# A change to a kernel

A Trainium2 kernel in raw Bass. Each change is traced through the code before it is run; then its result is given, and at the end why.

## The inputs

From the reference program:

~~~python
D_MODEL = 1024
BATCH = 1
SEQ = 1024
DEPTH = 2
DEC_BATCH = 8
DEC_SEQ = 16
PAST_LEN = 1024
CHUNK = 64
Q_BLOCK = 128
N_EVEN = (DEPTH + 1) // 2
N_ODD = DEPTH // 2
DN_ALPHA = (2.0 * DEPTH) ** 0.25
DN_BETA = (8.0 * DEPTH) ** -0.25
LN_EPS = 1e-5
NORM_EPS = 1e-6
ROPE_THETA = 500000.0
MLA_HEADS = 8
MLA_Q_LORA = 256
MLA_KV_LORA = 256
MLA_NOPE = 64
MLA_ROPE = 32
MLA_V = 64
MLA_SCALE = (MLA_NOPE + MLA_ROPE) ** -0.5
RET_HEADS = 8
RET_DK = 64
RET_DV = 64
RET_THETA = 10000.0
GLA_HEADS = 4
GLA_DK = 64
GLA_DV = 128
GLA_LOW_RANK = 16
GLA_GATE_NORM = 16.0
SWA_HEADS = 8
SWA_KV_HEADS = 2
SWA_GROUP = SWA_HEADS // SWA_KV_HEADS
SWA_HD = 64
WINDOW = 128
WINDOW_CHUNKS = WINDOW // CHUNK
SWA_ROT = SWA_HD // 4
SWA_SCALE = SWA_HD ** -0.5
D_FF = 2816
CONV_W = 3
EVEN_SIZES = (MLA_Q_LORA, MLA_KV_LORA, MLA_ROPE, RET_HEADS * RET_DK, RET_HEADS * RET_DK, RET_HEADS * RET_DV, RET_HEADS * RET_DV)
IN_EVEN = sum(EVEN_SIZES)
IN_ODD = sum(ODD_SIZES)
~~~

The reference program's inputs, by name, type and shape:

~~~text
x_prompt: float32 [1, 1024, 1024]
x_sample: float32 [8, 16, 1024]
cache_mla_ckv: float32 [1, 8, 1024, 256]
cache_mla_kpe: float32 [1, 8, 1024, 32]
state_ret: float32 [1, 8, 8, 64, 64]
state_gla: float32 [1, 8, 4, 64, 128]
cache_swa_k: float32 [1, 8, 128, 2, 64]
cache_swa_v: float32 [1, 8, 128, 2, 64]
state_ffn_conv: float32 [2, 8, 2, 5632]
w_in_even: float32 [1, 1024, 2592]
mla_q_norm: float32 [1, 256]
mla_w_uq: float32 [1, 256, 768]
mla_kv_norm: float32 [1, 256]
mla_w_ukv: float32 [1, 256, 1024]
ret_norm: float32 [1, 512]
w_out_even: float32 [1, 1024, 1024]
w_in_odd: float32 [1, 1024, 2320]
gla_w_a2: float32 [1, 16, 256]
gla_b_a: float32 [1, 256]
gla_norm: float32 [1, 512]
swa_sinks: float32 [1, 8]
w_out_odd: float32 [1, 1024, 1024]
ffn_w_up: float32 [2, 1024, 5632]
ffn_conv_w: float32 [2, 3, 5632]
ffn_conv_b: float32 [2, 5632]
ffn_w_down: float32 [2, 2816, 1024]
ln_mix_g: float32 [2, 1024]
ln_mix_b: float32 [2, 1024]
ln_ffn_g: float32 [2, 1024]
ln_ffn_b: float32 [2, 1024]
~~~

## The kernel

This version passes the check below. Parts that the changes do not touch are left out, as marked.

~~~python
from contextlib import contextmanager
import numpy as np
import concourse.bass as bass
from concourse import mybir
F = mybir.dt.float32
R = mybir.dt.float32r
ACT = mybir.ActivationFunctionType
ALU = mybir.AluOpType
AX = mybir.AxisListType
P = 128
D = 1024
KD = D // P
SEQ = 1024
TP = SEQ // P
NT = TP + 1
TOK = NT * P
# ... lines 17 to 21 left out
NORM_EPS = 1e-6
# ... lines 23 to 28 left out
GRP = 384
UW = 2 + SEQ + NB * (2 + ST)
US = 2 + SEQ
class Chain:
    def __init__(self, eng, sem):
        self.eng, self.sem, self.done, self.n, self.i, self.per = eng, sem, 0, 0, None, 0
    def __call__(self, ins):
        self.n += 1
        ins.then_inc(self.sem, 1)
        self.eng.wait_ge(self.sem, self.done + self.n + (0 if self.i is None else self.i * self.per))
    @contextmanager
    def loop(self, count, per):
# ... lines 41 to 44 left out
        assert self.n == per, (str(self.sem), "links in a turn:", self.n)
        self.done, self.n, self.i = self.done + count * per, 0, None
class Ctx:
    def __init__(self, nc, A):
        self.nc, self.A = nc, A
    def sb(self, name, shape, dt=F):
        return self.nc.alloc_sbuf_tensor(name, shape, dt)
    def sem(self, name):
        return self.nc.alloc_semaphore(name=name)
def one(ap, i):
    return ap[bass.ds(i, 1)].squeeze(0)
class Split:
    def __init__(self, c, name, n, width, src, ring=4):
        self.c, self.n, self.width, self.src, self.ring = c, n, width, src, ring
        self.raw = c.sb(name + "_raw", [P, ring, width])
        self.hi = c.sb(name + "_hi", [P, n, width], R)
        self.lo = c.sb(name + "_lo", [P, n, width], R)
        self.ld = [c.sem(f"{name}_loaded{s}") for s in range(ring)]
        self.w_hi = c.sem(name + "_hi_done")
        self.w_split = [c.sem(f"{name}_split_{e}") for e in ("pool", "dve")]
    def load(self, sp, i=0):
        for k in range(self.n):
            sp.wait_ge(self.w_split[k % 2], i * (self.n // 2) + k // 2 + 1)
            sp.dma_start(self.raw[:, k % self.ring, :], self.src(i, k)).then_inc(self.ld[k % self.ring], 16)
    def make_hi(self, act, i=0, ks=None):
        for k in ks or range(self.n):
            act.wait_ge(self.ld[k % self.ring], i * (self.n // self.ring) * 16 + (k // self.ring + 1) * 16)
            self.c.nc.scalar.activation(self.hi[:, k, :], self.raw[:, k % self.ring, :], ACT.Copy).then_inc(self.w_hi, 1)
    def free_slots(self, pool):
        for split in self.w_split:
            pool.sem_inc(split, self.ring // 2)
    def make_lo(self, eng, ops, half, i=0):
        for k in range(half, self.n, 2):
            eng.wait_ge(self.w_hi, i * self.n + k + 1)
            ops.tensor_tensor(self.lo[:, k, :], self.raw[:, k % self.ring, :],
                              self.hi[:, k, :].bitcast(F), ALU.subtract).then_inc(self.w_split[half], 1)
    def wait(self, pe, k, i=0):
        pe.wait_ge(self.w_split[k % 2], i * (self.n // 2) + k // 2 + 1 + self.ring // 2)
def mm3(nc, out, a, b, first, last):
    nc.tensor.matmul(out, a[0], b[0], start=first, stop=False)
    nc.tensor.matmul(out, a[0], b[1], start=False, stop=False)
    return nc.tensor.matmul(out, a[1], b[0], start=False, stop=last)
def project_tile(c, pe, w, t, out, cols, i=0):
    for k in range(KD):
        if t == 0:
            w.wait(pe, k, i)
        xs = slice(t * P, (t + 1) * P)
# ... lines 92 to 209 stand in the diff
def phase_mla_prompt(c, M):
    nc, A, PS = c.nc, c.A, c.PS
    V = c.sb("mla_v", [P, TP, 512])
    QH = c.sb("mla_qT", [P, 2, TOK])
    KTb = c.sb("mla_kTb", [P, SEQ])
    KT = (M.KT, KTb)
    wq = c.sb("mla_wq", [P, 2, 2, P])
    wk = c.sb("mla_wk", [P, 2, 2, NOPE])
    wkT = c.sb("mla_wkT", [NOPE, 2, 256])
    tmp = c.sb("rope_tmp", [P, GRP])
    Pb = c.sb("mla_p", [P, 2, D])
    PTs = c.sb("mla_pT", [P, 2, TP, P])
    mx, nm, rs, ri = (c.sb("mla_" + s, [P, 4]) for s in ("mx", "nm", "rs", "ri"))
    names = ("wv_loaded", "wA_loaded", "wB_loaded", "v_projected", "v_ready", "projected", "chunk_act", "chunk_dve", "key_rope",
             "abs_projected", "abs_ready", "scored", "max_ready", "exp_done", "transposed", "pT_dve", "pT_act", "pv_done", "o_written", "dve")
    (wvl, wla, wlb, vp, vr, prj, ca, cd, kcp, ap_, ar, sc, nms, ex, tr, ptd, pta, pv, ow, dch) = (c.sem("mla_" + s) for s in names)
# ... lines 226 to 229 left out
    def tok(i):
        return slice(i * P, (i + 1) * P)
# ... lines 232 to 235 left out
    with nc.Block() as block:
        @block.gpsimd
        def _(pool):
            pool.sem_inc(ap_, 2)
            pool.sem_inc(ow, 1)
        @block.sync
        def _(sp):
            sp.dma_start(M.wuv[:], A["w_uv"]).then_inc(wvl, 16)
            sp.dma_start(M.rows[:], A["mla_rows"]).then_inc(wvl, 16)
            with sp.Fori(0, MLA_H // 2) as r:
                for x in range(2):
                    h = 2 * r + x
                    sp.wait_ge(ap_, h + 1)
                    sp.dma_start(wq[:, x], one(A["w_uq"], h)).then_inc(wl[x], 16)
                    sp.dma_start(wk[:, x], one(A["w_uk"], h)).then_inc(wl[x], 16)
                    sp.dma_start(wkT[:, x], one(A["w_ukT"], h)).then_inc(wl[x], 16)
        @block.tensor
        def _(pe):
            pe.wait_ge(wvl, 32)
            for t in range(TP):
                if t >= 2:
                    pe.wait_ge(vr, t - 1)
                for s in range(2):
                    last = nc.tensor.matmul(PS[:, t % 2, :], M.latT[:, 2 + s, tok(t)], M.wuv[:, s, :], start=s == 0, stop=s == 1)
                last.then_inc(vp, 1)
            pe.wait_ge(vr, TP)
            with pe.Fori(0, MLA_H // 2) as r:
                def project(x, n):
# ... lines 264 to 273 left out
                    last.then_inc(prj, 1)
# ... lines 275 to 294 left out
                def evacuated(u):
# ... lines 296 to 298 left out
                def transposes(u):
                    pe.wait_ge(ex, U * r + u + 1)
                    if u:
                        evacuated(u - 1)
                    for b in range(u % TP + 1):
                        last = nc.tensor.transpose(PS[:, 4 + b // 4, tok(b % 4)], Pb[:, u % 2, tok(b)], c.ident[:])
                    last.then_inc(tr, 1)
# ... lines 306 to 335 left out
        def _(act):
            for t in range(TP):
                act.wait_ge(vp, t + 1)
                nc.scalar.activation(V[:, t, :], PS[:, t % 2, :], ACT.Copy).then_inc(vr, 1)
            with act.Fori(0, MLA_H // 2) as r:
                def chunk(x, n):
                    g = CHUNKS[n]
                    act.wait_ge(prj, 10 * r + 5 * x + n + 1)
# ... lines 344 to 348 left out
                def absorbed(x):
                    act.wait_ge(ap_, 2 * r + x + 3)
                    nc.scalar.activation(M.qabs[:, :, bass.ds(2 * r + x, 1), :].squeeze(2),
                                         PS[:, 7 if x else 5, 0:256].rearrange("p (s n) -> p s n", s=2), ACT.Copy).then_inc(ar, 1)
                def softmax(u):
                    if u >= 2:
                        act.wait_ge(tr, U * r + u - 1)
# ... lines 356 to 362 left out
                for u in range(U):
# ... lines 364 to 370 left out
                    if i >= 4:
                        act.wait_ge(tr, U * r + u + 1)
                        nc.scalar.activation(PTs[:, u % 2, 4:i + 1, :], PS[:, 5, 0:(i - 3) * P].rearrange("p (b n) -> p b n", n=P),
                                             ACT.Copy).then_inc(pta, 1)
        @block.vector
        def _(dve):
            link = Chain(dve, dch)
            nc.vector.tensor_copy(KTb[64:96, :], M.KT[64:96, 0:SEQ]).then_inc(kcp, 1)
            with link.loop(MLA_H // 2, 78) as r:
                def chunk(x, n):
                    g = CHUNKS[n]
                    dve.wait_ge(prj, 10 * r + 5 * x + n + 1)
                    xs = slice(g * GRP, (g + 1) * GRP)
# ... lines 384 to 387 left out
                    dve.sem_inc(cd, 1)
                    if g == 2:
                        link(nc.vector.tensor_copy(M.qpe[64:96, bass.ds(2 * r + x, 1), :].squeeze(1), QH[64:96, x, TP * P:]))
                def largest(u):
                    dve.wait_ge(sc, U * r + u + 1)
                    link(softmax_max(nc, dve, link, mx[:, u % 4:u % 4 + 1], nm[:, u % 4:u % 4 + 1], scored(u), MLA_SCALE))
                    dve.sem_inc(nms, 1)
                def finish(u):
# ... lines 396 to 400 left out
                    dve.sem_inc(ow, 1)
# ... lines 402 to 404 left out
                for u in range(U):
# ... lines 406 to 410 left out
                    dve.wait_ge(tr, U * r + u + 1)
# ... lines 412 to 415 left out
def phase_mla_sample(c, M):
    nc, A, PS = c.nc, c.A, c.PS
# ... lines 418 to 430 left out
    (kl0, kl1, ol_, vl, qd, sc, nms, ex, tr, pt, pv, orr, otr, otd, uv, dch) = (c.sem("ms_" + s) for s in names)
    rcd = c.sem("ms_reciprocal")
    kl = (kl0, kl1)
    scored = PS[:, 0:3, :].rearrange("p b n -> p (b n)")[:, 0:NK * P]
    def ge(eng, sem, v):
        if not isinstance(v, int) or v > 0:
            eng.wait_ge(sem, v)
# ... lines 438 to 447 left out
    with nc.Block() as block:
        @block.gpsimd
        def _(pool):
            for started in (otr, otd):
                pool.sem_inc(started, 1)
            pool.dma_start(ckv[:], A["c_ckv"][0]).then_inc(vl, 16)
            with pool.Fori(0, NB - 1) as b:
                pool.wait_ge(pv, b + 1)
                pool.dma_start(ckv[:], one(A["c_ckv"], b + 1)).then_inc(vl, 16)
        @block.sync
        def _(sp):
            sp.dma_start(M.KT[96:97, 0:NB * P], A["mla_own"]).then_inc(ol_, 16)
            def load(b, s):
                sp.dma_start(ckvT[:, s], one(A["c_ckvT"], b)).then_inc(kl[s], 16)
                sp.dma_start(kpeT[s][64:96, 0:PAST], one(A["c_kpeT"], b)).then_inc(kl[s], 16)
            load(0, 0)
            load(1, 1)
            with sp.Fori(0, NB // 2 - 1) as r:
                for s in range(2):
                    sp.wait_ge(sc, 2 * r + s + 1)
                    load(2 * r + 2 + s, s)
        @block.tensor
        def _(pe):
            def step(b, s, now, last1, last2):
# ... lines 472 to 490 left out
                if last1:
# ... lines 492 to 494 left out
                    last.then_inc(tr, 1)
# ... lines 496 to 509 left out
        def _(act):
            def step(b, s, now, last1, last2):
                if now:
                    act.wait_ge(nms, b + 1)
                    nc.scalar.activation(Pb[:, s, :], scored, ACT.Exp, bias=nm[:, s:s + 1], scale=MLA_SCALE, accum_out=rs[:, s:s + 1]).then_inc(ex, 1)
                if last1:
                    act.wait_ge(tr, b)
                    nc.scalar.activation(PTs[:, 1 - s, 4:NK, :], PS[:, 4:6, :].rearrange("p b n -> p (b n)")[:, 0:(NK - 4) * P]
                                         .rearrange("p (b n) -> p b n", n=P), ACT.Copy).then_inc(pt, 1)
                if last2:
                    act.wait_ge(otr, b)
                    for q in range(2):
                        last = nc.scalar.activation(olT[:, q, :, bass.ds((b - 2) * ST, ST)],
                                                    PS[:, 7, q * P:(q + 1) * P].rearrange("p (h t) -> p h t", h=MLA_H), ACT.Copy)
                    last.then_inc(otd, 1)
            slots(act, step)
        @block.vector
        def _(dve):
# ... lines 528 to 533 left out
            def step(b, s, now, last1, last2):
                if now:
                    dve.wait_ge(sc, b + 1)
                    nc.vector.tensor_reduce(out=mx[:, s:s + 1], in_=scored, axis=AX.X, op=ALU.max).then_inc(dch, 1)
                    dve.wait_ge(dch, b + 1)
# ... lines 539 to 546 left out
                if last1:
                    dve.wait_ge(tr, b)
# ... lines 549 to 556 left out
def phase_linear(c, ret, G=None):
    nc, A, PS = c.nc, c.A, c.PS
# ... lines 559 to 571 left out
    S = c.sb(tag + "_state", [DK, 3, P])
# ... lines 573 to 577 left out
    squares = c.sb(tag + "_squares", [P, NT * P])
    st = c.sb(tag + "_stat", [P, NT * HH])
    nrm = c.sb(tag + "_normw", [P, 512])
# ... lines 581 to 592 left out
    (cl, prj, cu, qkr, vgr, tr, qkT, sc, ptr, kv, sr, pv, orr, sti, sto, td, vmr, s0l, outs, s1r, dch, ach, qz, s0u, scr, out1) = (c.sem(f"{tag}_{s}") for s in names)
# ... lines 594 to 597 left out
    with nc.Block() as block:
        @block.sync
        def _(sp):
            w.load(sp, 0)
            sp.dma_start(nrm[:], A[tag + "_norm"].partition_broadcast(P)).then_inc(cl, 16)
# ... lines 603 to 609 left out
            for i in range(TURNS):
# ... lines 611 to 621 left out
                if ret:
                    for h in range(2):
                        sp.dma_start(A["o_ret_p"][2 * i + h], S[64 * h:64 * h + 64, TP % 3, 64 * h:64 * h + 64]).then_inc(outs, 16)
                else:
                    sp.dma_start(A["o_gla_p"][i], S[:, TP % 3, :]).then_inc(outs, 16)
# ... lines 627 to 633 left out
            sp.wait_ge(outs, 16 * HH * TURNS)
# ... lines 635 to 653 left out
        def _(pe):
            def project(n):
                i, t = n // NT, n % NT
                xs = slice(t * P, (t + 1) * P)
# ... lines 658 to 667 left out
                last.then_inc(prj, 1)
            def transposes(n):
                pe.wait_ge(qkr, n + 1)
                if n:
                    pe.wait_ge(qkT, n)
                for q in range(HH):
                    last = nc.tensor.transpose(PS[:, 2, q * P:(q + 1) * P], qk[:, n % 3, q * P:(q + 1) * P], c.ident[:])
                last.then_inc(tr, 1)
# ... lines 676 to 726 left out
        def _(act):
            def make_hi(i, ks):
                for k in ks:
                    if i:
                        if k < KD - 1:
                            act.wait_ge(cu, (KD - 1) * (i - 1) + k + 1)
                        else:
                            act.wait_ge(prj, 9 * i)
                    w.make_hi(act, i, (k,))
# ... lines 736 to 776 left out
        def _(dve):
            link = Chain(dve, dch)
            hs = lambda ap: ap.unsqueeze(1).broadcast_to([P, 4, ap.shape[-1]])
            def make_lo(i, ks):
                for k in ks:
                    dve.wait_ge(w.w_hi, i * KD + k + 1)
                    nc.vector.tensor_tensor(w.lo[:, k, :], w.raw[:, k % w.ring, :], w.hi[:, k, :].bitcast(F),
                                            ALU.subtract).then_inc(w.w_split[1], 1)
# ... lines 785 to 884 left out
def phase_gates(c, G):
    nc, A, PS = c.nc, c.A, c.PS
# ... lines 887 to 892 left out
    (cl, prj, gr, on, lg, gt, su, srd, dn, dch, ach, _) = (c.sem("gate_" + s) for s in names)
    with nc.Block() as block:
        @block.sync
        def _(sp):
            sp.dma_start(wa[:], A["w_a2b"]).then_inc(cl, 16)
            w.load(sp)
            sp.wait_ge(cl, 16)
        @block.gpsimd
        def _(pool):
            w.free_slots(pool)
            w.make_lo(pool, nc.gpsimd, 0)
            nc.gpsimd.memset(gaT[:], 1.0).then_inc(on, 1)
        @block.tensor
        def _(pe):
            for q in range(3):
                xs = slice(q * GRP, (q + 1) * GRP)
# ... lines 909 to 954 left out
        def _(dve):
            link = Chain(dve, dch)
            w.make_lo(dve, nc.vector, 1)
            dve.wait_ge(lg, 1)
            dve.wait_ge(ach, 1)
            gf = g[:].rearrange("p t n -> p (t n)")
            af = a[:].rearrange("p t n -> p (t n)")
            link(nc.vector.tensor_scalar(gf, lgp, 0.0, None, ALU.min))
            dve.wait_ge(ach, 3)
            link(nc.vector.tensor_tensor(gf, gf, af, ALU.subtract))
            nc.vector.tensor_scalar(gf, gf, 1.0 / 16.0, None, ALU.mult).then_inc(gt, 1)
            dve.wait_ge(su, 1)
            nc.vector.tensor_scalar(af, lgp, -80.0, 80.0, ALU.max, ALU.min).then_inc(dn, 1)
def phase_swa(c):
    nc, A, PS = c.nc, c.A, c.PS
# ... lines 970 to 988 left out
    (cl, chl, prj, qkr, vr, tr, qkT, sc, nms, ex, ptt, ptr, pta, pv, ow, outs, dch, cpy, ko) = (c.sem("swa_" + s) for s in names)
# ... lines 990 to 995 left out
    with nc.Block() as block:
        @block.sync
        def _(sp):
            w.load(sp)
            sp.dma_start(tab[:], A["swa_tab"]).then_inc(cl, 16)
            sp.dma_start(sk[:], A["sinks"].partition_broadcast(P)).then_inc(cl, 16)
            sp.dma_start(QT[HD:HD + 8].rearrange("p s h n -> p (s h n)"), A["swa_q_rows"]).then_inc(cl, 16)
            sp.dma_start(KT[HD:HD + 8, :], A["swa_k_rows"]).then_inc(cl, 16)
            sp.dma_start(cK[HD:HD + 8, :], A["swa_c_rows"]).then_inc(cl, 16)
            for n in ("k", "v"):
                sp.dma_start(A[f"o_swa_{n}_old"], A[f"c_swa_{n}_old"]).then_inc(cpy, 16)
            with sp.Fori(0, 2) as i:
                sp.wait_ge(pv, UN * i + 1)
                sp.dma_start(cK[0:HD, :], one(A["c_swa_kT"], i)).then_inc(chl, 16)
                sp.dma_start(cV[:], one(A["c_swa_v"], i)).then_inc(chl, 16)
            sp.wait_ge(outs, 64 + 1)
            sp.wait_ge(cpy, 32)
        @block.gpsimd
        def _(pool):
            for started in (pv, qkT, ow, prj, outs):
                pool.sem_inc(started, 1)
            w.free_slots(pool)
            w.make_lo(pool, nc.gpsimd, 0)
        @block.tensor
        def _(pe):
            with pe.Fori(0, 2) as i:
                def project(t):
                    xs = slice(t * P, (t + 1) * P)
# ... lines 1024 to 1029 left out
                def transposes(t):
                    pe.wait_ge(qkr, 9 * i + t + 1)
                    pe.wait_ge(qkT, 9 * i + t + 1)
                    for q in range(2):
                        nc.tensor.transpose(PS[:, 2, q * P:(q + 1) * P], qk[:, t % 3, q * P:(q + 1) * P], c.ident[:])
                    last = nc.tensor.transpose(PS[0:64, 3, 0:P], qk[:, t % 3, 256:320], c.ident[:])
                    last.then_inc(tr, 1)
# ... lines 1037 to 1115 left out
        def _(act):
            w.make_hi(act)
            with act.Fori(0, 2) as i:
# ... lines 1119 to 1131 left out
                for s in range(SLOTS):
# ... lines 1133 to 1147 left out
                    if s == FIRST:
# ... lines 1149 to 1151 left out
                        act.dma_start(one(A["o_swa_v"], i), v[:, TP - 1:NT, :]).then_inc(outs, 16)
                    if 0 <= s - FIRST - 1 < 4:
                        n = TP + s - FIRST - 1
                        act.wait_ge(ptt, UN * i + n + 1)
                        nc.scalar.activation(PTs[:, n % 2, 4:NK, :], PS[:, 4:6, :].rearrange("p b n -> p (b n)")[:, 0:(NK - 4) * P]
                                             .rearrange("p (b n) -> p b n", n=P), ACT.Copy).then_inc(pta, 1)
        @block.vector
        def _(dve):
# ... lines 1160 to 1162 left out
            with link.loop(2, 104) as i:
                hs = lambda ap: ap.unsqueeze(1).broadcast_to([P, 5, ap.shape[-1]])
                def rotate(t):
# ... lines 1166 to 1173 left out
                    dve.sem_inc(qkr, 1)
                    if t >= TP - 1:
                        if t == TP - 1:
                            dve.wait_ge(outs, 32 * i + 1)
                        link(nc.vector.tensor_copy(kro[:, t - TP + 1, :], qk[:, t % 3, 256:320]))
                        dve.sem_inc(ko, 1)
                def attend(n):
# ... lines 1181 to 1195 left out
                    dve.sem_inc(nms, 1)
# ... lines 1197 to 1203 left out
                def write_out(n):
# ... lines 1205 to 1212 left out
                    dve.sem_inc(ow, 1)
# ... lines 1214 to 1228 left out
class Norm:
    def __init__(self, c, tag, gain, bias):
# ... lines 1231 to 1236 left out
        self.ep, self.var, self.std, self.rs, self.nd, self.gd, self.xr = (c.sem(tag + s) for s in names)
    def set_eps(self, dve):
        self.nc.vector.memset(self.eps[:], LN_EPS).then_inc(self.ep, 1)
    def stats(self, dve, link, t):
# ... lines 1241 to 1245 left out
        dve.sem_inc(self.var, 1)
    def root(self, act, t):
        if t == 0:
            act.wait_ge(self.ep, 1)
        act.wait_ge(self.var, t + 1)
        v = self.mv[:, t % 2, 1:2]
        self.nc.scalar.activation(v, v, ACT.Sqrt, bias=self.eps[:]).then_inc(self.std, 1)
    def rstd(self, dve, link, t):
# ... lines 1254 to 1257 left out
        dve.sem_inc(self.rs, 1)
    def normalise(self, act, t):
        act.wait_ge(self.rs, t + 1)
        x = self.c.XM[:, t, :]
        self.nc.scalar.activation(x, x, ACT.Identity, bias=self.nb[:, t % 2:t % 2 + 1], scale=self.mv[:, t % 2, 1:2]).then_inc(self.nd, 1)
    def scale(self, pool, t):
        pool.wait_ge(self.nd, t + 1)
        x = self.c.XM[:, t, :]
        self.nc.gpsimd.tensor_tensor(x, x, self.gain, ALU.mult).then_inc(self.gd, 1)
    def add_bias(self, dve, t):
        dve.wait_ge(self.gd, t + 1)
        x = self.c.XM[:, t, :]
        self.nc.vector.tensor_tensor(x, x, self.bias, ALU.add).then_inc(self.xr, 1)
def phase_mix_out(c, layer):
    nc, A, PS = c.nc, c.A, c.PS
# ... lines 1273 to 1275 left out
    norm = Norm(c, tag, gb[:, 0, :], gb[:, 1, :])
# ... lines 1277 to 1280 left out
    (gl, xl, xu, mt, mh, ml, om, xt, xh, xlo, dch) = (c.sem(tag + s) for s in names)
    xl = (xl, c.sem(tag + "x_loaded1"))
    resid = A["x_in"] if layer == 0 else A["x1"]
    flat = lambda a, b: PS[:, a:b, :].rearrange("p b n -> p (b n)")
    with nc.Block() as block:
        @block.sync
        def _(sp):
            w.load(sp)
            for t in range(NT):
                if t < 2:
                    sp.wait_ge(w.w_split[t], 6)
                if t >= 2:
                    sp.wait_ge(xu, t - 1)
                sp.dma_start(xin[:, t % 2, :], resid[t]).then_inc(xl[t % 2], 16)
                if t == 1:
                    for half, n in enumerate(("ln_mix_g", "ln_mix_b")):
                        w.wait(sp, 6 + half)
                        sp.dma_start(gb[:, half, :], A[n][layer].partition_broadcast(P)).then_inc(gl, 16)
        @block.gpsimd
        def _(pool):
            w.free_slots(pool)
            w.make_lo(pool, nc.gpsimd, 0)
            pool.wait_ge(gl, 32)
            for t in range(NT):
                norm.scale(pool, t)
        @block.tensor
        def _(pe):
# ... lines 1308 to 1313 left out
            def x_t(t):
                pe.wait_ge(norm.xr, t + 1)
                if t:
                    pe.wait_ge(xlo, t)
# ... lines 1318 to 1340 left out
        def _(act):
            def mix_hi(t):
# ... lines 1343 to 1345 left out
                nc.scalar.activation(mTh[:, t % 2].rearrange("p k n -> p (k n)"), flat(0, 2), ACT.Copy).then_inc(mh, 1)
            def x_hi(t):
                act.wait_ge(xt, t + 1)
                nc.scalar.activation(c.xTh[:, :, t * P:(t + 1) * P], flat(6, 8).rearrange("p (k n) -> p k n", n=P), ACT.Copy).then_inc(xh, 1)
# ... lines 1350 to 1362 left out
        def _(dve):
            link = Chain(dve, dch)
            norm.set_eps(dve)
            def mix_lo(t):
                dve.wait_ge(mh, t + 1)
                nc.vector.tensor_tensor(mTl[:, t % 2].rearrange("p k n -> p (k n)"), flat(0, 2), mTh[:, t % 2].rearrange("p k n -> p (k n)").bitcast(F),
                                        ALU.subtract).then_inc(ml, 1)
            def x_lo(t):
                dve.wait_ge(xh, t + 1)
                ts = slice(t * P, (t + 1) * P)
                nc.vector.tensor_tensor(c.xTl[:, :, ts], flat(6, 8).rearrange("p (k n) -> p k n", n=P), c.xTh[:, :, ts].bitcast(F),
                                        ALU.subtract).then_inc(xlo, 1)
            mix_lo(0)
            w.make_lo(dve, nc.vector, 1)
            for t in range(NT):
# ... lines 1378 to 1386 left out
                dve.sem_inc(xu, 1)
# ... lines 1388 to 1393 left out
def phase_ffn(c, layer):
    nc, A, PS = c.nc, c.A, c.PS
    tag = f"ff{layer}_"
    wraw = c.sb(tag + "wraw", [P, 2, D])
    whi = c.sb(tag + "whi", [P, 2, KD, P], R)
    wlo = c.sb(tag + "wlo", [P, 2, KD, P], R)
# ... lines 1400 to 1412 left out
    (cl, la, lb, ld, uh, us, dh, dsp, um, ur, c0, cvd, hl, sk, si, gr, ghd, gs, dm, ad, outs, dch) = (c.sem(tag + s) for s in names)
    lab = (la, lb)
    def ge(eng, sem, v):
        if not isinstance(v, int) or v > 0:
            eng.wait_ge(sem, v)
# ... lines 1418 to 1427 left out
    with nc.Block() as block:
        @block.sync
        def _(sp):
            def step(j, par):
                for ab in range(2):
                    ge(sp, us, 2 * j + ab - 1)
                    sp.dma_start(wraw[:, ab, :], pick(A["w_up"][layer, :, ab], j)).then_inc(lab[ab], 16)
                if isinstance(j, int) and j == 0:
                    sp.dma_start(cw[:], A["conv_w"][layer]).then_inc(cl, 16)
                    sp.dma_start(old[:], A["conv_old"][layer]).then_inc(cl, 16)
                ge(sp, dsp, j)
                sp.dma_start(draw[:], pick(A["w_down"][layer], j)).then_inc(ld, 16)
            chunks(sp, step)
            sp.wait_ge(sk, 2 * NJ)
            sp.dma_start(A["o_conv"][layer], new[:]).then_inc(outs, 16)
            sp.wait_ge(outs, 16)
        @block.gpsimd
        def _(pool):
            for started in (ad, dm):
                pool.sem_inc(started, 1)
            def split_up(j, ab):
                pool.wait_ge(uh, 2 * j + ab + 1)
                nc.gpsimd.tensor_tensor(wlo[:, ab].rearrange("p k n -> p (k n)"), wraw[:, ab, :],
                                        whi[:, ab].rearrange("p k n -> p (k n)").bitcast(F), ALU.subtract).then_inc(us, 1)
            def step(j, par):
# ... lines 1453 to 1457 left out
                nc.gpsimd.tensor_tensor(dlo[:, par, :], draw[:], dhi[:, par, :].bitcast(F), ALU.subtract).then_inc(dsp, 1)
                for ab in range(2):
                    pool.wait_ge(ur, 6 * j + 3 * ab + 3)
                    keep = new[:, ab, cols(j, 18, 18)]
# ... lines 1462 to 1467 left out
                nc.gpsimd.tensor_tensor(gl[:, par, :], gf[:], gh[:, par, :].bitcast(F), ALU.subtract).then_inc(gs, 1)
# ... lines 1469 to 1474 left out
        def _(pe):
            def up(j):
                for ab in range(2):
                    pe.wait_ge(us, 2 * j + ab + 1)
                    for q in range(3):
                        ge(pe, ur, 6 * j + 3 * ab + q - 2)
                        xs = slice(q * GRP, (q + 1) * GRP)
# ... lines 1482 to 1505 left out
        def _(act):
            def hi_up(j, ab):
                act.wait_ge(lab[ab], 16 * j + 16)
                ge(act, um, 6 * j + 3 * ab - 3)
                nc.scalar.activation(whi[:, ab].rearrange("p k n -> p (k n)"), wraw[:, ab, :], ACT.Copy).then_inc(uh, 1)
            def step(j, par):
                act.wait_ge(ld, 16 * j + 16)
                ge(act, dm, 9 * j - 9 + 1)
                nc.scalar.activation(dhi[:, par, :], draw[:], ACT.Copy).then_inc(dh, 1)
                for ab in range(2):
# ... lines 1516 to 1529 left out
                    nc.scalar.activation(cv[:, ab, 2:], u[:, ab, 2:], ACT.Identity, bias=cw[:, ab, cols4(j, 3)], scale=cw[:, ab, cols4(j, 2)]).then_inc(c0, 1)
# ... lines 1531 to 1535 left out
                nc.scalar.activation(gh[:, par, :], gf[:], ACT.Copy).then_inc(ghd, 1)
# ... lines 1537 to 1543 left out
        def _(dve):
            def col4(j, n):
                return slice(4 * j + n, 4 * j + n + 1) if isinstance(j, int) else bass.ds(4 * j + n, 1)
            def conv(j, ab):
                dve.wait_ge(c0, 2 * j + ab + 1)
                nc.vector.scalar_tensor_tensor(cv[:, ab, 2:], u[:, ab, 1:UW - 1], cw[:, ab, col4(j, 1)], cv[:, ab, 2:], ALU.mult, ALU.add).then_inc(dch, 1)
                dve.wait_ge(dch, 2 * j + ab + 1)
                nc.vector.scalar_tensor_tensor(cv[:, ab, 2:], u[:, ab, 0:UW - 2], cw[:, ab, col4(j, 0)], cv[:, ab, 2:], ALU.mult, ALU.add).then_inc(cvd, 1)
# ... lines 1552 to 1558 left out
            def add(j, t, par):
                dve.wait_ge(dm, 9 * j + t + 2)
                b = 3 + 2 * ((t + par) % 2)
                nc.vector.tensor_tensor(c.XM[:, t, :], c.XM[:, t, :], PS[:, b:b + 2, :].rearrange("p b n -> p (b n)"), ALU.add).then_inc(ad, 1)
# ... lines 1563 to 1583 left out
def phase_ffn_norm(c, layer):
    nc, A, PS = c.nc, c.A, c.PS
    tag = f"fn{layer}_"
    gb = c.sb(tag + "gb", [P, 2, D])
    norm = Norm(c, tag, gb[:, 0, :], gb[:, 1, :])
    names = ("consts", "x_transposed", "xT_hi", "xT_ready", "dve", "stored")
    (cl, xt, xh, xlo, dch, outs) = (c.sem(tag + s) for s in names)
# ... lines 1591 to 1593 left out
    with nc.Block() as block:
        @block.sync
        def _(sp):
            sp.dma_start(gb[:, 0, :], A["ln_ffn_g"][layer].partition_broadcast(P)).then_inc(cl, 16)
            sp.dma_start(gb[:, 1, :], A["ln_ffn_b"][layer].partition_broadcast(P)).then_inc(cl, 16)
            for t in range(NT):
                sp.wait_ge(norm.xr, t + 1)
                sp.dma_start(dst[t], c.XM[:, t, :]).then_inc(outs, 16)
            sp.wait_ge(outs, 16 * NT)
        @block.gpsimd
        def _(pool):
            pool.wait_ge(cl, 32)
            for t in range(NT):
                norm.scale(pool, t)
        if more:
            @block.tensor
            def _(pe):
                for t in range(NT):
                    pe.wait_ge(norm.xr, t + 1)
                    if t >= 2:
                        pe.wait_ge(xlo, t - 1)
                    for k in range(KD):
                        last = nc.tensor.transpose(PS[:, 2 * (t % 2) + k // 4, (k % 4) * P:(k % 4 + 1) * P], c.XM[:, t, k * P:(k + 1) * P], c.ident[:])
                    last.then_inc(xt, 1)
        @block.scalar
        def _(act):
            for t in range(NT + 3):
                if more and t >= 3:
                    s = t - 3
                    act.wait_ge(xt, s + 1)
                    nc.scalar.activation(c.xTh[:, :, s * P:(s + 1) * P], flat(2 * (s % 2), 2 * (s % 2) + 2).rearrange("p (k n) -> p k n", n=P),
                                         ACT.Copy).then_inc(xh, 1)
                if t < NT:
                    norm.root(act, t)
                    norm.normalise(act, t)
        @block.vector
        def _(dve):
            link = Chain(dve, dch)
            norm.set_eps(dve)
            for t in range(NT + 3):
                if t < NT:
                    norm.stats(dve, link, t)
                if 2 <= t < NT + 2:
                    norm.add_bias(dve, t - 2)
                if more and t >= 3:
                    s = t - 3
                    ts = slice(s * P, (s + 1) * P)
                    dve.wait_ge(xh, s + 1)
                    nc.vector.tensor_tensor(c.xTl[:, :, ts], flat(2 * (s % 2), 2 * (s % 2) + 2).rearrange("p (k n) -> p k n", n=P),
                                            c.xTh[:, :, ts].bitcast(F), ALU.subtract).then_inc(xlo, 1)
                if t < NT:
                    norm.rstd(dve, link, t)
class Bag:
    pass
def build(nc, A, mask_columns, stages=99):
    c = Ctx(nc, A)
    c.at = mask_columns
    c.xTh = c.sb("xT_hi", [P, KD, TOK], R)
    c.xTl = c.sb("xT_lo", [P, KD, TOK], R)
    c.XM = c.sb("x_or_mix", [P, NT, D])
    c.ident = c.sb("ident", [P, P])
    c.PS = nc.alloc_psum_tensor("psum", [P, 8, 512], F)
    c.masks = c.sb("masks", list(A["masks"].shape))
# ... lines 1657 to 1663 stand in the diff
        M.KT = c.sb("mla_kT", [P, TOK])
        M.T = c.sb("mla_tab", [P, TOK])
        M.ckv_s = c.sb("ckv_new", [P, 256])
        run(phase_latents, M)
        M.rows = c.sb("mla_rows", list(A["mla_rows"].shape))
        M.qabs = c.sb("q_abs", [P, 2, MLA_H, P])
        M.qpe = c.sb("q_pe", [P, MLA_H, P])
        M.wuv = c.sb("w_uv", [P, 2, 512])
        if stages > 1:
            run(phase_mla_prompt, M)
        if stages > 2:
            run(phase_mla_sample, M)
    if stages > 3:
        run(phase_linear, True)
    if stages > 4:
        run(phase_mix_out, 0)
    if stages > 5:
        run(phase_ffn, 0)
    if stages > 6:
        run(phase_ffn_norm, 0)
    if stages > 7:
        with nc.cleanup_on_exit():
# ... lines 1686 to 1690 left out
            run(phase_gates, G)
            run(phase_linear, False, G)
    if stages > 8:
        run(phase_swa)
    if stages > 9:
        run(phase_mix_out, 1)
        run(phase_ffn, 1)
        run(phase_ffn_norm, 1)
# ... lines 1699 to 1702 left out
def constants():
# ... lines 1704 to 1706 left out
    out = {"ident": np.eye(P, dtype=np.float32)}
# ... lines 1708 to 1717 left out
    groups = {"masks": ("TRI", "TRIS", "MID", "OWN8", "SEL"), "mla_rows": ("ROW", "NEG"), "mla_own": ("OWN",)}
# ... lines 1719 to 1730 left out
    kr = np.zeros((8, NT, P))
    for e in range(2):
        for half in range(2):
            qr[2 * e + half, e] = tok // 64 == half
        kr[2 * e, e:TP:2, 64:] = NEG
        kr[2 * e + 1, 1 - e:TP:2, :64] = NEG
    qr[:, 2] = (np.arange(NB)[:, None] == stream[None, :])[:, None]
    kr[:, TP] = NEG * (np.arange(NB)[:, None] != stream[None, :])
    out["swa_q_rows"], out["swa_k_rows"] = qr.reshape(8, -1), kr.reshape(8, -1)
    out["swa_c_rows"] = NEG * (np.arange(NB)[:, None] != np.repeat(np.arange(NB), P)[None, :])
    cos, sin = rope_angles(pos, ROPE, 500000.0)
    out["kpe_tab"] = np.concatenate([cos.T, cos.T, -sin.T, sin.T], 0)
# ... lines 1743 to 1751 left out
    for kind, (local, length) in enumerate(((tok, P), (tok % ST, ST))):
        for pair in range(4):
            for h in range(2):
                g = gamma[2 * pair + h]
                pw[:, kind, pair, h] = np.exp(g * (local + 1))
                pw[:, kind, pair, 2 + h] = np.exp(-g * (local + 1)) * HD ** -0.5
                gd[64 * h:64 * h + 64, pair, kind] = np.exp(g * length)
    out["ret_pow"] = pw.reshape(P, 2, 16)
    out["ret_decay"] = gd
    out["ret_blocks"] = (tok[:, None] // 64 == tok[None, :] // 64)
    return {n: np.ascontiguousarray(a, dtype=np.float32) for n, a in out.items()}, cols
def layout(x):
    f = {n: np.asarray(a) for n, a in x.items()}
# ... lines 1765 to 1771 stand in the diff
    out["w_lat"] = np.concatenate([we[:, :512], kpe, sw, kpe, sw], 1).reshape(KD, P, 640)
    parts = [we[:, 544 + 512 * n:544 + 512 * (n + 1)].reshape(D, 4, P) for n in range(4)]
    out["w_ret"] = np.stack(parts, 2).transpose(1, 0, 2, 3).reshape(4, KD, P, 512)
    uq = f["mla_w_uq"][0].reshape(2, P, MLA_H, 96)
    uq = np.concatenate([uq, uq[..., 80:96], uq[..., 64:80]], -1)
    out["w_uq"] = uq.transpose(2, 1, 0, 3)
    ukv = f["mla_w_ukv"][0].reshape(2, P, MLA_H, 128)
    out["w_uk"] = ukv[..., :64].transpose(2, 1, 0, 3)
    out["w_ukT"] = ukv[..., :64].transpose(2, 3, 0, 1).reshape(MLA_H, 64, 256)
    out["w_uv"] = ukv[..., 64:].transpose(1, 0, 2, 3).reshape(P, 2, 512)
    out["lat_norm"] = np.concatenate([f["mla_q_norm"][0], f["mla_kv_norm"][0]])
    ckv = f["cache_mla_ckv"][0]
    out["c_ckv"] = ckv.reshape(NB, PAST // P, P, 256).transpose(0, 2, 1, 3)
# ... lines 1785 to 1790 left out
    out["w_out0"] = f["w_out_even"][0].reshape(KD, P, D)
    out["w_out1"] = f["w_out_odd"][0].reshape(KD, P, D)
    wo = f["w_in_odd"][0]
    q, k = (wo[:, 256 * n:256 * (n + 1)].reshape(D, 4, 64) for n in range(2))
    v, g = (wo[:, 512 * n:512 * (n + 1)].reshape(D, 4, P) for n in (1, 2))
# ... lines 1796 to 1798 left out
    q = wo[:, 1552:2064].reshape(D, 2, 256)
    k = wo[:, 2064:2192].reshape(D, 2, 64)
    v = wo[:, 2192:2320].reshape(D, 2, 64)
# ... lines 1802 to 1809 left out
    out["w_up"] = up.transpose(0, 4, 3, 2, 1, 5).reshape(2, NJ, 2, P, D)
    out["w_down"] = f["ffn_w_down"].reshape(2, NJ, P, D)
# ... lines 1812 to 1818 left out
OUTPUTS = {
    "o_y": (NT, P, D), "o_ckv_p": (SEQ, 256), "o_ckv_s": (P, 256), "o_kpe": (ROPE, TOK),
# ... lines 1821 to 1824 left out
def returned(o):
    y = o["o_y"].reshape(TOK, D)
    kpe = o["o_kpe"].T
# ... lines 1828 to 1835 left out
    kp, ks, vp, vs = kv
# ... lines 1837 to 1847 left out
    A = {n[3:]: nc.dram_tensor(n, a.shape, mybir.dt.from_np(a.dtype), kind="ExternalInput").ap() for n, a in arrays.items()}
    for n, shape in OUTPUTS.items():
        A[n] = nc.dram_tensor(n, shape, F, kind="ExternalOutput").ap()
# ... lines 1851 to 1854 left out
~~~

## The check

Each version is built for the chip and then run in the instruction-level simulator with its race detector on. The run must end, and the outputs must be finite and agree with the reference within bounds. A version can fail by a data race, a semaphore race, a deadlock, NaN or inf, wrong values, a read of memory that it has not written, or a refusal by the build. The simulator fills memory that was never written with NaN and refuses most reads of bytes that still belong to an earlier tile. The race detector takes semaphore waits and drains, with what follows from them, as order. Queue order serves between TensorE's matmuls and transposes, except in the row-tile case below; on another engine it does not order a compute instruction's write after an earlier compute instruction's read, whatever the distance. It also counts as data races, when nothing orders them, two engines on one PSUM bank and 32-partition quadrant, reads included; two matmuls from different row tiles of one tiling mode into one bank and quadrant; and two Pool instructions in which different Q7 cores both read or both write the same 16 partitions, the cores being counted from each operand's start partition. A wait on an engine's compute instruction covers its earlier compute instructions. Most reads of SBUF or PSUM bytes last written under another tensor's name are refused, padding included.

## Change 1, to the kernel above

~~~diff
--- before.py
+++ after.py
@@ -92,118 +92,173 @@
         last = mm3(c.nc, out, (c.xTh[:, k, xs], c.xTl[:, k, xs]), (w.hi[:, k, cols], w.lo[:, k, cols]),
                    k == 0, k == KD - 1)
     return last
-def phase_start(c):
-    nc, A = c.nc, c.A
-    ld, hi, ms = c.sem("start_loaded"), c.sem("start_hi"), c.sem("start_done")
-    raw = c.XM
-    rawf = raw[:].rearrange("p t d -> p (t d)")
-    hif = c.xTh[:].rearrange("p k t -> p (k t)")
-    lof = c.xTl[:].rearrange("p k t -> p (k t)")
-    with nc.Block() as block:
-        @block.sync
-        def _(sp):
-            sp.dma_start(c.ident[:], A["ident"]).then_inc(ms, 16)
-            sp.dma_start(c.masks[:], A["masks"]).then_inc(ms, 16)
-            sp.dma_start(rawf, A["xT"]).then_inc(ld, 16)
-            sp.wait_ge(ms, 32)
-        @block.scalar
-        def _(act):
-            act.wait_ge(ld, 16)
-            for k in range(KD):
-                s = slice(k * TOK, (k + 1) * TOK)
-                nc.scalar.activation(hif[:, s], rawf[:, s], ACT.Copy).then_inc(hi, 1)
-        @block.vector
-        def _(dve):
-            for k in range(KD):
-                dve.wait_ge(hi, k + 1)
-                s = slice(k * TOK, (k + 1) * TOK)
-                nc.vector.tensor_tensor(lof[:, s], rawf[:, s], hif[:, s].bitcast(F), ALU.subtract)
 def phase_latents(c, M):
     nc, A, PS = c.nc, c.A, c.PS
-    w = Split(c, "wlat", KD, 640, lambda i, k: A["w_lat"][k], ring=2)
+    whi = c.sb("wlat_hi", [P, KD, 640], R)
+    wlo = c.sb("wlat_lo", [P, KD, 640], R)
     lat = c.sb("lat", [P, NT, 512])
     sq = c.sb("lat_sq", [P, 256])
     ss = c.sb("lat_ss", [P, NT * 2])
     nrm = c.sb("lat_norm", [P, 512])
     tmp = c.sb("kpe_tmp", [P, GRP])
-    prj, ev, tr, tev, kp = (c.sem("lat_" + s) for s in ("projected", "evacuated", "transposed", "latT_ready", "kpe_projected"))
-    rs_in, rs_out, nd, ld, outs, dch, ach = (c.sem("lat_" + s) for s in
-                                       ("squares", "rstd", "normed", "consts", "stored", "dve", "act"))
+    names = ("hi", "w_hi", "x_lo", "w_lo_pool", "w_lo_dve", "projected", "evacuated", "transposed", "latT_ready", "kpe_projected", "kpe_ready",
+             "squares", "rstd", "normed", "consts", "stored", "dve", "act", "new_kept")
+    (xh, wh, xlo, wlp, wlv, prj, ev, tr, tev, kp, kr, rs_in, rs_out, nd, ld, outs, dch, ach, kept) = (c.sem("lat_" + n) for n in names)
+    xld = [c.sem(f"lat_x_loaded{t}") for t in range(NT)]
+    wld = [c.sem(f"lat_w_loaded{k}") for k in range(KD)]
+    latf, latTf = (a[:].rearrange("p q n -> p (q n)") for a in (lat, M.latT))
+    HEAD = 3
+    HALVES = (slice(0, 6), slice(6, NT))
+    BANK = (0, 1, 5)
+    def raw(k):
+        return latTf[:, 640 * k:640 * (k + 1)] if k < KD - 1 else latf[:, 7 * 512:7 * 512 + 640]
+    def rawx(t):
+        return c.XM[:, t, :].rearrange("p (k n) -> p k n", n=P)
+    def arrive(x, w):
+        x(0)
+        for k in range(KD):
+            w(k)
+            if k in (1, 4):
+                x(1 + k // 4)
+        for t in range(HEAD, NT):
+            x(t)
     with nc.Block() as block:
         @block.sync
         def _(sp):
-            w.load(sp)
+            arrive(lambda t: sp.dma_start(c.XM[:, t, :], A["xT"][t]).then_inc(xld[t], 16),
+                   lambda k: sp.dma_start(raw(k), A["w_lat"][k]).then_inc(wld[k], 16))
             sp.dma_start(nrm[:], A["lat_norm"].partition_broadcast(P)).then_inc(ld, 16)
             sp.dma_start(M.T[64:128, :], A["kpe_tab"]).then_inc(ld, 16)
-            sp.wait_ge(nd, 1)
+            sp.dma_start(c.ident[:], A["ident"]).then_inc(ld, 16)
+            sp.dma_start(c.masks[:], A["masks"]).then_inc(ld, 16)
+            sp.wait_ge(nd, NT)
             sp.dma_start(A["o_ckv_p"].rearrange("(t p) c -> p t c", p=P), lat[:, 0:TP, 256:512]).then_inc(outs, 16)
             sp.dma_start(A["o_ckv_s"], lat[:, TP, 256:512]).then_inc(outs, 16)
-            sp.wait_ge(kp, 4)
+            sp.wait_ge(kr, 3)
             sp.dma_start(A["o_kpe"], M.KT[64:96, :]).then_inc(outs, 16)
             sp.wait_ge(outs, 48)
+            sp.wait_ge(ld, 64)
         @block.gpsimd
         def _(pool):
-            w.free_slots(pool)
-            w.make_lo(pool, nc.gpsimd, 0)
+            for k in range(0, KD, 2):
+                pool.wait_ge(wh, k + 1)
+                nc.gpsimd.tensor_tensor(wlo[:, k, :], raw(k), whi[:, k, :].bitcast(F), ALU.subtract).then_inc(wlp, 1)
         @block.tensor
         def _(pe):
-            for t in range(NT):
-                if t >= 2:
-                    pe.wait_ge(ev, t - 1)
-                project_tile(c, pe, w, t, PS[:, t % 2, :], slice(0, 512)).then_inc(prj, 1)
-            for g in range(3):
-                for k in range(KD):
-                    xs = slice(g * GRP, (g + 1) * GRP)
-                    last = mm3(nc, PS[:, 2 + g, 0:GRP], (w.hi[:, k, 512:640], w.lo[:, k, 512:640]),
-                               (c.xTh[:, k, xs], c.xTl[:, k, xs]), k == 0, k == KD - 1)
-                last.then_inc(kp, 1)
-            pe.wait_ge(nd, 1)
-            for t in range(NT):
+            def tile(t, k):
+                xs = slice(t * P, (t + 1) * P)
+                return mm3(nc, PS[:, BANK[t % 3], :], (c.xTh[:, k, xs], c.xTl[:, k, xs]), (whi[:, k, 0:512], wlo[:, k, 0:512]),
+                           k == 0, k == KD - 1)
+            def kpe(g, k):
+                xs = slice(g * GRP, (g + 1) * GRP)
+                return mm3(nc, PS[:, 2 + g, 0:GRP], (whi[:, k, 512:640], wlo[:, k, 512:640]), (c.xTh[:, k, xs], c.xTl[:, k, xs]),
+                           k == 0, k == KD - 1)
+            def transposes(t):
+                pe.wait_ge(nd, t + 1)
                 if t >= 2:
                     pe.wait_ge(tev, t - 1)
                 for q in range(4):
                     last = nc.tensor.transpose(PS[:, 6 + t % 2, q * P:(q + 1) * P], lat[:, t, q * P:(q + 1) * P], c.ident[:])
                 last.then_inc(tr, 1)
+            pe.wait_ge(xlo, HEAD)
+            for k in range(KD):
+                pe.wait_ge((wlp, wlv)[k % 2], k // 2 + 1)
+                for t in range(HEAD):
+                    last = tile(t, k)
+                    if k == KD - 1:
+                        last.then_inc(prj, 1)
+                last = kpe(0, k)
+            last.then_inc(kp, 1)
+            for t in range(HEAD, NT):
+                pe.wait_ge(xlo, t + 1)
+                pe.wait_ge(ev, t - 2)
+                for k in range(KD):
+                    last = tile(t, k)
+                last.then_inc(prj, 1)
+            pe.wait_ge(ld, 64)
+            for g in (1, 2):
+                for k in range(KD):
+                    last = kpe(g, k)
+                last.then_inc(kp, 1)
+                if g == 1:
+                    for t in range(6):
+                        transposes(t)
+            for t in range(6, NT):
+                transposes(t)
         @block.scalar
         def _(act):
-            w.make_hi(act)
-            for t in range(NT):
+            def hi_x(t):
+                act.wait_ge(xld[t], 16)
+                nc.scalar.activation(c.xTh[:, :, t * P:(t + 1) * P], rawx(t), ACT.Copy).then_inc(xh, 1)
+            def hi_w(k):
+                act.wait_ge(wld[k], 16)
+                nc.scalar.activation(whi[:, k, :], raw(k), ACT.Copy).then_inc(wh, 1)
+            def evacuate(t):
                 act.wait_ge(prj, t + 1)
                 for s in range(2):
                     if t or s:
                         act.wait_ge(ach, 2 * t + s)
-                    nc.scalar.activation(sq[:], PS[:, t % 2, s * 256:(s + 1) * 256], ACT.Square,
+                    nc.scalar.activation(sq[:], PS[:, BANK[t % 3], s * 256:(s + 1) * 256], ACT.Square,
                                          accum_out=ss[:, 2 * t + s:2 * t + s + 1]).then_inc(ach, 1)
-                nc.scalar.activation(lat[:, t, :], PS[:, t % 2, :], ACT.Copy).then_inc(ev, 1)
-            act.wait_ge(rs_in, 1)
-            nc.scalar.activation(ss[:], ss[:], ACT.Ln).then_inc(ach, 1)
-            act.wait_ge(ach, 2 * NT + 1)
-            nc.scalar.activation(ss[:], ss[:], ACT.Exp, scale=-0.5).then_inc(rs_out, 1)
+                nc.scalar.activation(lat[:, t, :], PS[:, BANK[t % 3], :], ACT.Copy).then_inc(ev, 1)
+            def root(n):
+                act.wait_ge(rs_in, n + 1)
+                h = ss[:, 2 * HALVES[n].start:2 * HALVES[n].stop]
+                nc.scalar.activation(h, h, ACT.Ln).then_inc(ach, 1)
+                act.wait_ge(ach, 2 * NT + n + 1)
+                nc.scalar.activation(h, h, ACT.Exp, scale=-0.5).then_inc(rs_out, 1)
+            def keep(t):
+                act.wait_ge(tr, t + 1)
+                nc.scalar.activation(M.latT[:, :, t * P:(t + 1) * P], PS[:, 6 + t % 2, :].rearrange("p (q n) -> p q n", q=4), ACT.Copy).then_inc(tev, 1)
+            arrive(hi_x, hi_w)
             for t in range(NT):
-                act.wait_ge(tr, t + 1)
-                nc.scalar.activation(M.latT[:, :, t * P:(t + 1) * P],
-                                     PS[:, 6 + t % 2, :].rearrange("p (q n) -> p q n", q=4), ACT.Copy).then_inc(tev, 1)
+                evacuate(t)
+            root(0)
+            for t in range(6):
+                keep(t)
+            root(1)
+            for t in range(6, NT):
+                keep(t)
         @block.vector
         def _(dve):
             link = Chain(dve, dch)
-            w.make_lo(dve, nc.vector, 1)
-            dve.wait_ge(ld, 32)
-            dve.wait_ge(ev, NT)
-            nc.vector.tensor_scalar(ss[:], ss[:], 1.0 / 256, NORM_EPS, ALU.mult, ALU.add).then_inc(rs_in, 1)
-            dve.wait_ge(rs_out, 1)
-            for t in range(NT):
-                for s in range(2):
-                    x = lat[:, t, s * 256:(s + 1) * 256]
-                    last = nc.vector.scalar_tensor_tensor(x, x, ss[:, 2 * t + s:2 * t + s + 1],
-                                                          nrm[:, s * 256:(s + 1) * 256], ALU.mult, ALU.mult)
-            last.then_inc(nd, 1)
-            for g in range(3):
+            def lo_x(t):
+                dve.wait_ge(xh, t + 1)
+                ts = slice(t * P, (t + 1) * P)
+                nc.vector.tensor_tensor(c.xTl[:, :, ts], rawx(t), c.xTh[:, :, ts].bitcast(F), ALU.subtract).then_inc(xlo, 1)
+            def lo_w(k):
+                if k % 2:
+                    dve.wait_ge(wh, k + 1)
+                    nc.vector.tensor_tensor(wlo[:, k, :], raw(k), whi[:, k, :].bitcast(F), ALU.subtract).then_inc(wlv, 1)
+            def mean(n):
+                h = ss[:, 2 * HALVES[n].start:2 * HALVES[n].stop]
+                dve.wait_ge(ev, HALVES[n].stop)
+                nc.vector.tensor_scalar(h, h, 1.0 / 256, NORM_EPS, ALU.mult, ALU.add).then_inc(rs_in, 1)
+            def norm(n):
+                dve.wait_ge(rs_out, n + 1)
+                for t in range(HALVES[n].start, HALVES[n].stop):
+                    for s in range(2):
+                        x = lat[:, t, s * 256:(s + 1) * 256]
+                        last = nc.vector.scalar_tensor_tensor(x, x, ss[:, 2 * t + s:2 * t + s + 1],
+                                                              nrm[:, s * 256:(s + 1) * 256], ALU.mult, ALU.mult)
+                    last.then_inc(nd, 1)
+            def kpe(g):
                 dve.wait_ge(kp, g + 1)
                 xs = slice(g * GRP, (g + 1) * GRP)
                 nc.vector.tensor_tensor(M.KT[64:96, xs], PS[64:96, 2 + g, 0:GRP], M.T[64:96, xs], ALU.mult)
                 link(nc.vector.tensor_tensor(tmp[64:96, :], PS[96:128, 2 + g, 0:GRP], M.T[96:128, xs], ALU.mult))
                 link(nc.vector.tensor_tensor(M.KT[64:96, xs], M.KT[64:96, xs], tmp[64:96, :], ALU.add))
-            nc.vector.tensor_copy(M.ckv_s[:], lat[:, TP, 256:512]).then_inc(kp, 1)
+                dve.sem_inc(kr, 1)
+            arrive(lo_x, lo_w)
+            dve.wait_ge(ld, 64)
+            kpe(0)
+            mean(0)
+            mean(1)
+            norm(0)
+            kpe(1)
+            norm(1)
+            nc.vector.tensor_copy(M.ckv_s[:], lat[:, TP, 256:512]).then_inc(kept, 1)
+            kpe(2)
 def softmax_max(nc, dve, link, mx, nm, scores, scale):
     link(nc.vector.tensor_reduce(out=mx, in_=scores, axis=AX.X, op=ALU.max))
     return nc.vector.tensor_scalar(nm, mx, -scale, None, ALU.mult)
@@ -1657,7 +1712,6 @@
     def run(phase, *args):
         with nc.cleanup_on_exit():
             phase(c, *args)
-    run(phase_start)
     with nc.cleanup_on_exit():
         M = Bag()
         M.latT = c.sb("latT", [P, 4, TOK])
@@ -1765,7 +1819,7 @@
     out = {}
     xs = np.concatenate([f["x_prompt"].reshape(SEQ, D), f["x_sample"].reshape(P, D)])
     out["x_in"] = xs.reshape(NT, P, D)
-    out["xT"] = xs.T.reshape(KD, P, TOK).transpose(1, 0, 2).reshape(P, KD * TOK)
+    out["xT"] = xs.reshape(NT, P, KD, P).transpose(0, 3, 2, 1).reshape(NT, P, D)
     we = f["w_in_even"][0]
     kpe = we[:, 512:544]
     sw = np.concatenate([kpe[:, 16:], kpe[:, :16]], 1)
~~~

### Trace

1. Hunks in order.
 - `phase_start` goes: its loads of `ident`, `masks` and x, and its hi/lo split, move into `phase_latents`.
 - `phase_latents`: `Split` is replaced by `whi`, `wlo` and `raw(k)`, which borrows `latT` (k<7) or `lat` (k=7). New semaphores are `xld[9]`, `wld[8]`, `xh`, `wh`, `xlo`, `wlp`, `wlv`, `kr`, `kept`. Projection banks become 0, 1, 5; kpe keeps 2, 3, 4; transposes keep 6, 7. Norm statistics run in two halves, tiles 0-5 and 6-8, and `nd` counts per tile.
 - `build`: `run(phase_start)` goes.
 - `layout`: `xT` becomes [NT, P, D].

2. Layout of x. `xs.reshape(NT, P, KD, P).transpose(0, 3, 2, 1)` gives (tile, feature in chunk, chunk, token). `rawx(t)` splits D as (k n) with n=128, so element [p,k,n] is feature 128k+p of token n. The copy into `c.xTh[:, :, t*P:(t+1)*P]` matches what `tile` and `kpe` index. Values hold.

3. Borrowed space. `raw(6)` is columns 3840:4480 of `latT`'s 4·1152 = 4608, and `raw(7)` is 3584:4224 of `lat`'s 9·512 = 4608. Both fit. The old ring of 2·640·4 = 5120 bytes is gone, so SBUF shrinks. Each raw slice is written by DMA under the same tensor's name as it is read. `XM` is likewise DMA-written before `act.wait_ge(xld[t], 16)` passes.

4. Can borrowed bytes be overwritten too soon? `evacuate(7)` writes `lat` 3584:4096, inside `raw(7)`. It waits `prj` >= 8. Before any `prj` increment the PE has waited `wlv` >= 4, the DVE subtraction for k=7, and that waited `wh` >= 8. Both readers are done. `keep(0)` overwrites `raw(0)`; it waits `tr`, and the PE had already waited `wlp` >= 4 and `wlv` >= 4. This closes by those PE waits.

5. Arrival order on three queues: x0, w0, w1, x1, w2, w3, w4, x2, w5, w6, w7, x3..x8. ACT counts `xh` and `wh` in this order; DVE waits `xh` t+1 and, for odd k, `wh` k+1; Pool waits `wh` 1, 3, 5, 7. PE begins after `xlo` >= 3, which implies tiles 0-2 hi and lo, and each k waits `(wlp, wlv)[k % 2]` >= k//2+1. The lo increments follow the hi writes, so `whi` is covered. `xld` and `wld` have one DMA each, so no intermediate count is ambiguous. `ld` takes four DMAs and every wait asks for the full 64.

6. PSUM. The first loop keeps banks 0, 1, 5 and 2 open together. Does one group clear another? The Trainium skill's PSUM page limits `first_mm`'s clearing to the output's own 2 KiB bank, and these are different banks. Tile 3 reuses bank 0 after `ev` >= 1, tile 5 bank 5 after `ev` >= 3, tile 8 bank 5 after `ev` >= 6, each being exactly the evacuation of t-3; `ev` sits on the Copy after both Squares. Banks 6 and 7 wait `tev` >= t-1. DVE reads bank 2+g after `kp` >= g+1, and nothing writes that bank later.

7. Could the new interleaving deadlock? ACT: arrive, evacuate 0-8, `root(0)`, keep 0-5, `root(1)`, keep 6-8. DVE: arrive, `kpe(0)`, `mean(0)` (ev 6), `mean(1)` (ev 9), `norm(0)`, `kpe(1)`, `norm(1)`, copy, `kpe(2)`. PE: tiles, kpe(1), transposes 0-5, kpe(2), transposes 6-8. `root(0)` needs `rs_in` 1; transposes 0-5 need `nd` 1..6 from `norm(0)`; `root(1)` needs `rs_in` 2, already given; `norm(1)` needs `rs_out` 2, after keep(5), after tr 6. No cycle. SP's `nd` 9 and `kr` 3 are reached.

8. ACT statistics. `ach` reaches 18 after nine tiles; `root(0)`'s Ln makes 19 and waits 2·9+0+1 = 19; `root(1)` makes and waits 20. Columns 0:12 and 12:18 of `ss` are disjoint. `mean(0)` on 0:12 after `ev` 6 may run beside ACT's accumulations into 12:18, which are other bytes.

9. DVE neighbours. `norm(n)` reads `lat` after `mean(1)`'s wait on `ev` 9, and `ss` after `rs_out`. In `kpe`, the unlinked product into `M.KT` is followed by a link whose wait covers it before the in-place add. `kr` is raised after the last link. `sem_inc(kr)` is therefore safe for the output DMA.

10. The copy `nc.vector.tensor_copy(M.ckv_s[:], lat[:, TP, 256:512]).then_inc(kept, 1)`. Which instruction last wrote its source? In `norm(1)`, the last trip t=8, s=1 has x = `lat[:, 8, 256:512]` as output and does `last.then_inc(nd, 1)`. The very next DVE instruction is this copy. Is there a wait by DVE between? `norm(1)` waits only `rs_out` 2 at its start; no DVE wait on `nd` appears anywhere; the next one is `dve.wait_ge(kp, g + 1)` in `kpe(2)`, after the copy.
 In the old text the three `kpe(g)` calls stood between, each with `link(...)` waiting on `dch`; a wait on an engine's later instruction covers the earlier scale. The move of `kpe(2)` behind the copy, and of `kpe(0)` and `kpe(1)` before `norm(1)`, removed every such wait.

11. Does queue order on DVE close it? The Trainium skill's Vector engine page says the drain between DVE operations does not make a same-engine read after write safe, and that a copy of the tail of a tile just written by the previous op, without a semaphore, read its last columns stale. The detector credits waits and drains; between compute instructions its queue-order credit is for TensorE. The write and the read share all 128 partitions and 256 columns, adjacent in the stream. Nothing orders them: a data race on `lat`.

12. Remaining places. `kept` is never waited, but that concerns only the end of the block; the removed `phase_start` likewise left its final subtraction without a semaphore, so the block's end must do the ordering for later readers of `M.ckv_s`. Pool's subtractions all start at partition 0, so cores match. `ident` and `masks` are complete before PE's transposes by `ld` 64.

13. Weighing. Counts, banks, borrowed bytes and deadlock order all close. One fault stands, and it is present on every schedule because it lies in one engine's program order: `tensor_copy` reads `lat[:, 8, 256:512]` right after the unwaited scaling that writes it. The forecast is a data race report in `phase_latents`, before any value comparison.

Verdict before the run: it fails with a data race (chance of passing: 5 in 100).

### Result

The version failed with a data race.

~~~text
RaceCondition: Single-core race (core 0)
READ(lat) without proper synchronization with prior op WRITE(lat) which is DVE instruction #39, but this READ is only synchronized with DVE instructions through #33.
Prior Instruction I-635 : DVE TensorScalarPtr out=[dt.float32@lat_set+4352:[[4608, 128], [1, 256]]] in=[dt.float32@lat_set+4352:[[4608, 128], [1, 256]], dt.float32@lat_ss_set+17:[[18, 128], [1, 1]], dt.float32@lat_norm_set+256:[[512, 128], [1, 256]]] op0=AluOpType.mult reverse0=False op1=AluOpType.mult reverse1=False apply_transpose=False is_tensor_scalar_addr=False is_scalar_tensor_tensor=True is_tensor_tensor_scan=False negate_second_output=False  update:S[lat_normed]++1
Current Instruction I-636 : DVE TensorCopy out=[dt.float32@ckv_new_set:[[256, 128], [1, 256]]] in=[dt.float32@lat_set+4352:[[4608, 128], [1, 256]]]  update:S[lat_new_kept]++1
~~~

## Trying a fix

Step 10 found it: DVE #39 is the last scaling of `norm(1)`, the READ is the `M.ckv_s` copy, and #33 is the linked add ending `kpe(1)`. The copy needs a completion wait; `nd` at `NT` supplies it without moving `kpe(2)`.

~~~diff
--- before.py
+++ after.py
@@ -258,4 +258,5 @@
             kpe(1)
             norm(1)
+            dve.wait_ge(nd, NT)
             nc.vector.tensor_copy(M.ckv_s[:], lat[:, TP, 256:512]).then_inc(kept, 1)
             kpe(2)
~~~

`nd` gets one increment per tile, six in `norm(0)` and three in `norm(1)`, so 9 means the scaling that wrote `lat[:, 8, 256:512]` has completed. All nine come from earlier DVE instructions, so the wait adds no cycle and no count changes. The links of `kpe(2)` still follow the copy and cover it. The remaining risk is a second fault hidden behind this report, perhaps in a later phase or a left-out line. Chance of passing: 91 in 100.

The patched version passed the check.

The pass confirms that one DVE wait on `nd` at 9 cures the fault. The patched version was not run on a chip. All of change 1's reordering stays; the patch gives up only the freedom of the copy, and of the `kpe(2)` work queued behind it, to start before the last scaling has completed. Moving the copy behind `kpe(2)` would also order it after the scaling, since a `link` there waits on a later DVE instruction, but no wait in the printed block would then cover the copy itself; that version was not run.

## Why change 1 failed

The rule is the check's: waits and drains, with what follows from them, count as order, and between compute instructions queue order serves only TensorE's matmuls and transposes, except in the row-tile case. Before the change, the `link` waits of three `kpe` rounds stood between scaling and copy.

On a chip, the Vector engine page says the drain does not make a same-engine read after write safe and measured a stale tail. No run here shows whether this full-width fp32 copy would read stale columns.

The trace in hindsight. Step 10 decided it: it asked which instruction last wrote the copy's source and whether DVE waited in between. Step 11 gave the rule. Recounted and correct: `ach` 18, 19 and 20, `ev` 1, 3 and 6, `raw(6)` 3840:4480, and the arrival order. Step 12 rests on a guess that "the block's end must do the ordering" for `kept`. The final subtraction of `phase_start` does not prove it: in the old `phase_latents` the PE waited on a later DVE subtraction before it read those bytes, and that wait covers the earlier one. The patched version's pass does not test that guess for this copy: `kpe(2)` still follows it, and its `link` waits cover the copy before the block ends. The patched version leaves the statistics' schedule as traced, so its pass bears out steps 7 and 8 under the check.

To carry over. When instructions of an engine other than TensorE are reordered, check each read against that engine's last write of the same bytes, and each write against its earlier reads and writes of them, for a wait or a drain, with what follows from it, that orders the pair: a wait belonging to unrelated work, such as a `link` in a moved block, may have been the only thing ordering the pair.
